# A change to a kernel

A Trainium2 kernel in raw Bass. Each change is traced through the code before it is run; then its result is given, and at the end why.

## The inputs

From the reference program:

~~~python
D_MODEL = 1024
BATCH = 1
SEQ = 512
DEPTH = 1
DEC_BATCH = 8
DEC_SEQ = 4
PAST_LEN = 4096
PAGE_SIZE = 128
HEAD_DIM = 64
NSA_HEADS = 8
NSA_KV_GROUPS = 2
NSA_REP = NSA_HEADS // NSA_KV_GROUPS
NSA_N_BRANCH = 3
CMP_BLOCK = 32
CMP_STRIDE = 16
CMP_SPAN = CMP_BLOCK // CMP_STRIDE
CMP_HIDDEN = 128
SEL_BLOCK = 64
N_SEL = 16
NSA_WINDOW = 512
BLOCKS_PER_PAGE = PAGE_SIZE // SEL_BLOCK
DIL_CONFIGS = ((128, 1), (512, 4), (2048, 16))
N_DIL_GROUPS = 3
DIL_HEADS = 8
SGU_CHUNK = 128
SGU_GROUPS = 8
SGU_WIDTH = SGU_GROUPS * HEAD_DIM
D_FF = 4 * D_MODEL
N_BRANCHES = 3
NSA_Q_W = NSA_HEADS * HEAD_DIM
NSA_KV_W = NSA_KV_GROUPS * HEAD_DIM
DIL_W = DIL_HEADS * HEAD_DIM
COL_SPLITS = (NSA_Q_W, 2 * NSA_N_BRANCH * NSA_KV_W, NSA_N_BRANCH * NSA_HEADS, 3 * N_DIL_GROUPS * DIL_W, 2 * SGU_WIDTH, N_BRANCHES * D_MODEL)
D_IN = sum(COL_SPLITS)
SPLIT_POINTS = tuple(int(c) for c in np.cumsum(COL_SPLITS)[:-1])
BLOCK_Q = 128
SEL_Q_BLOCK = 32
FORCED_SCORE = 1e4
RMS_EPS = 1e-6
~~~

The reference program's inputs, by name, type and shape:

~~~text
x_prompt: float32 [1, 512, 1024]
x_sample: float32 [8, 4, 1024]
cache_cmp_kv: float32 [320, 1, 128, 2, 2, 64]
cache_sel_kv: float32 [320, 1, 128, 2, 2, 64]
cache_win_kv: float32 [8, 1, 512, 2, 2, 64]
cache_dil1_kv: float32 [8, 1, 128, 2, 8, 64]
cache_dil2_kv: float32 [8, 1, 512, 2, 8, 64]
cache_dil3_kv: float32 [8, 1, 2048, 2, 8, 64]
page_table: int32 [8, 32]
norm_mix_g: float32 [1, 1024]
w_in: float32 [1, 1024, 10008]
cmp_pe: float32 [1, 2, 32, 64]
cmp_w1: float32 [1, 2, 2048, 128]
cmp_b1: float32 [1, 2, 128]
cmp_w2: float32 [1, 2, 128, 64]
sgu_ln_g: float32 [1, 512]
sgu_ln_b: float32 [1, 512]
sgu_w: float32 [1, 8, 128, 128]
sgu_b: float32 [1, 8, 128]
w_branch_a: float32 [1, 512, 1024]
w_branch_b: float32 [1, 512, 1024]
w_branch_c: float32 [1, 512, 1024]
w_out: float32 [1, 1024, 1024]
norm_mlp_g: float32 [1, 1024]
w_up: float32 [1, 1024, 4096]
w_down: float32 [1, 4096, 1024]
norm_final_g: float32 [1024]
~~~

## The kernel

This version passes the check below. Parts that the changes do not touch are left out, as marked.

~~~python
from contextlib import ExitStack
import numpy as np
import concourse.bass as bass
from concourse import mybir
F32 = mybir.dt.float32
I32 = mybir.dt.int32
ALU = mybir.AluOpType
ACT = mybir.ActivationFunctionType
AX = mybir.AxisListType
P = 128
D = 1024
KD = D // P
# ... lines 13 to 114 left out
U_KV = U_U + 4
U_DIL = U_KV + 7
U_MIX = U_DIL + 36
U_BR = U_MIX + 24
GP = 8
# ... lines 120 to 123 left out
def weight_stream(w_in, w_a, w_b, w_c, w_out, w_up, w_down):
# ... lines 125 to 141 left out
    for p in range(4):
        for n in range(9):
            unit(U_DIL + 10 * p + n, w_in, 1304 + n * 512 + P * p + np.arange(P))
# ... lines 145 to 147 left out
    for f in range(12):
        two = [P * (2 * (f // 3) + h) + np.arange(P) for h in range(2)]
        for h in range(2):
            u = 2 * f + h
            unit(U_MIX + u if u >= 4 else U_DIL + 10 * u + 9, w_in, at + f % 3 * D + two[h])
# ... lines 153 to 171 left out
        "win_v": win[:, :, 1].reshape(B, 4, P, P).transpose(0, 2, 1, 3),
    }
    k, v = [], []
    for c, dilation in zip(dil, (1, 4, 16)):
        r = min(dilation, S)
        rows = c.reshape(B, 128, dilation, 2, 512)[:, :, :r].transpose(0, 2, 1, 3, 4)
        k.append(rows[:, :, :, 0].reshape(B, r * 128, 4, P).transpose(0, 3, 2, 1))
        v.append(rows[:, :, :, 1].transpose(0, 2, 1, 3))
    out["dil_k0"] = k[0].reshape(B, P, 512)
    out["dil_k12"] = np.stack(k[1:], 1).transpose(0, 3, 1, 2, 4)
    out["dil_v"] = np.concatenate(v, 2)
    return out
class Chain:
    def __init__(self, eng, sem):
        self.eng, self.sem, self.n, self.base, self.per = eng, sem, 0, 0, 0
    def on(self, eng):
        self.eng = eng
        return self
    def link(self, ins):
        self.n += 1
        ins.then_inc(self.sem, 1)
        self.wait()
    def count(self, ins):
        self.n += 1
        ins.then_inc(self.sem, 1)
    def wait(self):
        at = self.base + self.n
        hold(self.eng, self.sem, at)
    def enter(self, turn, per):
        self.start, self.per, self.base = self.n, per, turn * per
    def leave(self, turns):
        got = self.n - self.start
        assert got == self.per, f"a turn of {self.sem} has {got} counts"
        self.n += self.per * (turns - 1)
        self.base = 0
MET = [None, 32]
def hold(eng, sem, value):
    if not isinstance(value, int):
        eng.wait_ge(*MET)
    eng.wait_ge(sem, value)
def trunk(nc, t):
    ctx = ExitStack()
    with ctx:
        def sb(name, shape, stack=ctx, dt=F32):
            return stack.enter_context(nc.sbuf_tensor(name, shape, dt))
        def sem(name):
            return ctx.enter_context(nc.semaphore(name))
        banks = [ctx.enter_context(nc.psum_tensor(f"bank{i}", [P, 512], F32)) for i in range(8)]
        con = sb("con", [P, C_END])
        row = sb("row", [P, R_END])
        norm_g = sb("norm_g", [P, 3, KD])
        hT = sb("hT", [P, KD, NT])
        oaT = sb("oaT", [P, R, NT])
        obT = sb("obT", [P, 4, NT])
        ocT = sb("ocT", [P, 4, NT])
        qaS = sb("qaS", [P, R, NS])
        kvS = sb("kvS", [P, 6, NS])
        qkS = sb("qkS", [P, 4, 9, NS])
        bgate = sb("bgate", [P, 2, 3])
# ... lines 231 to 237 stand in the diff
        MET[0] = sm["const_landed"]
        dve_chain = Chain(None, sm["dve_chain"])
        def ring_slot(wr, u):
            return wr[:, u % RING, :]
        class Track:
            put = 0
        bulk = [("dil3", b) for b in range(B)] + [("dil2", b) for b in range(B)] \
            + [("dil1", b) for b in range(B)] + [("win", b) for b in range(B)]
        sent = {"n": 0}
        def bulk_copies(eng, n):
            for name, b in bulk[sent["n"]:sent["n"] + n]:
# ... lines 249 to 263 stand in the diff
                if u >= RING:
                    sp.wait_ge(sm["w_used"], u - RING + 1)
                sp.dma_start(ring_slot(wr, u), t["w"][u]).then_inc(w_landed[u % RING], 16)
        def unit_landed(eng, u, turn=0, per=0):
            hold(eng, w_landed[u % RING], turn * (per // RING * 16) + 16 * (u // RING + 1))
        LAST_PAGE = t["cmp_pages"].shape[0] - 1
        def page_numbers(engine, at, n):
            return nc.values_load_multi_w_load_instructions(
                pt[0:1, at:at + n], engines=(engine,), min_val=0, max_val=LAST_PAGE,
                skip_runtime_bounds_check_because="the table is clamped on the chip")[1]
        pc = ExitStack()
        w1 = sb("w1", [P, 2, 16, HID], pc)
        w2 = sb("w2", [HID, 2, DH], pc)
        pe_t = sb("pe_t", [P, 2, 16], pc)
        b1 = sb("b1", [HID, 2], pc)
        bias = sb("bias", [HID, 2], pc)
        xk = sb("xk", [P, KD * NT], pc)
        xT = xk[:, :].rearrange("p (k q) -> p k q", k=KD)
        kc = xk[:, 0:B * NSEG].rearrange("p (b n) -> p b n", b=B)
        vc = xk[:, B * NSEG:2 * B * NSEG].rearrange("p (b c n) -> p b c n", b=B, c=2)
        pt = sb("pt", [1, B * PAGES], pc, I32)
        pR = ExitStack()
        p1 = ExitStack()
        p12 = ExitStack()
        wr = sb("wring", [P, RING, UNIT], pR)
        att = sb("att", [P, 5904], pR)
        ht = sb("ht", [P, 3, 4 * HT], pR)
        HH = {"B11": hT[:, 0:4, 0:HT], "T3": hT[:, 0:4, HT:NT], "B21": hT[:, 4:8, 0:HT],
              "B22": hT[:, 4:8, HT:NT]}
        for i, name in enumerate(("T1", "T2", "T4")):
            HH[name] = ht[:, i, :].rearrange("p (k q) -> p k q", k=4)
        att_m = sb("att_m", [P, 2, 6], pR)
        att_d = sb("att_d", [P, 2, 6], pR)
        qaT = sb("qaT", [P, R, SEQ], p12)
        kvT = sb("kvT", [P, 6, SEQ], p12)
        v_nat = sb("v_nat", [P, 2, NI, P], p12)
        gate_n = sb("gate_n", [P, NI, 24], p12)
        newn = sb("newn", [NS, 4, P], p12)
        gate_s = sb("gate_s", [NS, 24], p12)
        def sq(k):
            return oaT[:, k, :] if k < 4 else obT[:, k - 4, :]
        rstd = sb("rstd", [P, NT], p1)
        gate_t = sb("gate_t", [24, NT], p1)
        uT = att[:, 0:4 * NT].rearrange("p (n q) -> p n q", n=4)
        vn = att[:, 4 * NT:4 * NT + (NI + 1) * 512].rearrange("p (i c) -> p i c", i=NI + 1)
        tmp = att[:, 5 * NT + 2560 - NT:5 * NT + 2560]
        tmp2 = att[:, 5 * NT + 2560:6 * NT + 2560]
        mean = sb("mean", [P, 1], p1)
        var = sb("var", [P, NI + 1], p1)
        ln_gb = sb("ln_gb", [P, 2, 512], p1)
        wsT = sb("wsT", [P, 8, P], p1)
        ws4 = sb("ws4", [NS, 8, NS], p1)
        bs = sb("bs", [P, 4, P + NS], p1)
        rcol = sb("rcol", [P, NI + 1], p1)
        s_t_read = sem("t_read")
        s_t_readS = sem("t_readS")
        s_tr_ready = sem("tr_ready")
        s_tr_read = sem("tr_read")
        s_gexp = sem("gate_tanh")
# ... lines 323 to 360 left out
        def t_tile(pe, wr, u, n, turn=0, per=0, m=P):
            unit_landed(pe, u, turn, per)
# ... lines 363 to 372 left out
        with nc.Block() as block:
            @block.sync
            def _(sp):
# ... lines 376 to 394 left out
                load_units(sp, wr, RING, U_DIL - RING)
# ... lines 396 to 401 left out
                sp.dma_start(t["kvT"], kvT[:, :, :]).then_inc(sm["out_done"], 16)
                sp.dma_start(t["kvS"], kvS[:, :, :]).then_inc(sm["out_done"], 16)
                sp.wait_ge(s_v_ready, NI + 1)
                sp.dma_start(t["sgu_v"], vn[0:NS, NI, :]).then_inc(sm["out_done"], 16)
# ... lines 406 to 411 left out
            def _(pool):
                pool.wait_ge(s_sgl, 16 * 9)
                bulk_copies(pool, 4)
            @block.scalar
            def _(act):
                ch = Chain(act, sm["act_chain"])
# ... lines 418 to 467 left out
            def _(dve):
                ch = dve_chain.on(dve)
# ... lines 470 to 501 left out
                for i, at in enumerate(ROWS):
# ... lines 503 to 519 left out
                    dve.tensor_scalar(v, v, mean[0:m, 0:1], None, ALU.subtract).then_inc(s_ln, 1)
# ... lines 521 to 581 left out
            def _(pe):
                pe.wait_ge(sm["const_landed"], 32)
                for k in range(4):
                    if k % 2 == 0:
                        unit_landed(pe, U_V + k // 2)
# ... lines 587 to 595 left out
                for i in ROWS:
                    for k in range(4, KD):
                        if i == ROWS[0] and k % 2 == 0:
                            unit_landed(pe, U_V + k // 2)
# ... lines 600 to 614 left out
                for n in range(15):
# ... lines 616 to 619 left out
                    elif n >= 10:
# ... lines 621 to 765 left out
        class Parts:
# ... lines 767 to 770 left out
            def take(self, n=None):
                n = self.left if n is None else min(n, self.left)
# ... lines 773 to 1022 left out
        with nc.Block() as block:
            @block.sync
            def _(sp):
# ... lines 1026 to 1028 left out
                load_units(sp, wr, U_DIL, RING)
            @block.gpsimd
            def _(pool):
# ... lines 1032 to 1034 left out
                for i in range(2):
                    for b in range(B):
                        pool.dma_start(t["new_win"][b, 512 - S:512, P * i:P * i + P],
                                       newn[S * b:S * b + S, 2 + i, :]).then_inc(sm["store_done"], 16)
                pool.wait_ge(s_rows, 16)
                pool.wait_ge(sm["store_done"], 16 * 2 * B)
# ... lines 1041 to 1080 left out
            def _(dve):
                ch = dve_chain.on(dve)
# ... lines 1083 to 1106 left out
                for n in range(len(PAIRS)):
# ... lines 1108 to 1125 left out
                    elif n < 8:
                        out, x, y = (("T1", "T3", "B11"), ("T2", "B22", "T1"), ("T3", "B22", "T3"),
                                     ("T4", "B21", "T2"))[n // 2]
                        ch.link(dve.tensor_tensor(HH[out], HH[x], HH[y], ALU.subtract))
# ... lines 1130 to 1172 left out
        sum1, sum2 = w1f[:, 3328:3840], att[:, 5120:5632]
        px = att[:, 5632:5632 + HT]
        u2, u3 = con[:, C_MC:C_MC + HT], con[:, C_CMP:C_CMP + HT]
        s_hf = sem("product_ready")
        s_px = sem("first_product_kept")
        s_ps = sem("product_summed")
        s_pw = sem("weights_summed")
# ... lines 1180 to 1185 left out
        DPAIRS = 20 + (GP - 4) // 2
# ... lines 1187 to 1195 left out
        for b in range(STEPS):
            FIRST_GROUP += [FIRST_GROUP[-1] + (5 if b % 4 == 0 else 0) + flip_groups(b) + 1]
        def group_at(b, kind, k):
            at = FIRST_GROUP[b]
            if kind == "turn":
                return at + k
            at += 5 if b % 4 == 0 else 0
            return at + (k if kind == "flip" else flip_groups(b))
        def group_bank(n):
            return banks[4 + n % 2]
        def head(b, hh):
            return att[:, 2560 * (b % 2) + 1280 * hh:2560 * (b % 2) + 1280 * hh + 1280]
        class Fill:
            def __init__(self):
                self.n, self.left = 0, 140
            def step(self, b):
                self.left = 35 if b < 12 else 28 * (DPAIRS - 20) // 4
            def take(self, n=None):
                n = self.left if n is None else min(n, self.left)
                self.left -= n
                self.n += n
                return range(self.n - n, self.n)
        def ends(mults):
            return [(n // 28, DORDER[n // 4 % 7]) for n in mults if n % 4 == 3]
        def product_at(p, n):
            return 7 * p + DORDER.index(n)
        def product_bank(p, n):
            return banks[6 + product_at(p, n) % 2][:, 0:HT]
        def quarters(p):
            a, b = ring_slot(wr, U_DIL + 2 * p), ring_slot(wr, U_DIL + 2 * p + 1)
            return a[:, 0:512], a[:, 512:1024], b[:, 0:512], b[:, 512:1024]
        def unit_home(s):
            if s >= 40:
                return dq2[:, 0, s - 40, :]
            return obT[:, 3, :] if s % 10 == 9 else dq2[:, s // 10 % 2, s % 10, :]
        def gate_of(s):
            return s - 36 if s >= 40 else s // 10
        def is_gate(s):
            return s >= 40 or s % 10 == 9
        def products_pe(pe, mults):
            for m in mults:
                p, n, k = m // 28, DORDER[m // 4 % 7], m % 4
                q = m // 4
                if k == 0:
                    if n == 1:
                        for u in range(2):
                            unit_landed(pe, U_DIL + 2 * p + u)
                    if n in (6, 7, 5, 3):
                        pe.wait_ge(s_pw, 4 * p + {6: 3, 7: 2, 5: 1, 3: 4}[n])
                    if q >= 2:
                        pb, nb = (q - 2) // 7, DORDER[(q - 2) % 7]
                        if nb == 1:
                            pe.wait_ge(s_px, pb + 1)
                        else:
                            pe.wait_ge(s_ps, 7 * pb + DREAD[nb])
                a11, a12, a21, a22 = quarters(p)
                w, x = {1: (a11, "B11"), 2: (a12, "B21"), 3: (a12, "B22"), 4: (a22, "T4"),
                        5: (sum1, "T1"), 6: (sum2, "T2"), 7: (a21, "T3")}[n]
                mm = pe.matmul(product_bank(p, n), w[:, P * k:P * k + P], HH[x][:, k, :],
# ... lines 1255 to 1275 stand in the diff
                    act.wait_ge(s_hf, product_at(p, 1) + 1)
                    if p:
                        act.wait_ge(s_ps, 7 * (p - 1) + 2)
                    act.activation(px, product_bank(p, 1), ACT.Copy).then_inc(s_px, 1)
                if n == 3:
                    for u in range(2):
                        s = 2 * p + u
                        if is_gate(s):
                            act.wait_ge(s_ps, 7 * p + 7)
                            act.activation(unit_home(s), unit_home(s), ACT.Tanh, scale=0.5
                                           ).then_inc(s_gt, 1)
        def sums_dve(dve, mults):
            for p, n in ends(mults):
                if n == 1:
                    continue
                a, b = unit_home(2 * p), unit_home(2 * p + 1)
                at, x = 7 * p, product_bank(p, n)
                dve.wait_ge(s_hf, product_at(p, n) + 1)
                if n == 2:
                    s = 2 * p
                    if s % 10 == 0 and 20 <= s < 40:
                        dve.wait_ge(s_st[s // 10 % 2], 16 * (s // 20))
                    elif s >= 40:
# ... lines 1299 to 1305 stand in the diff
                    dve.wait_ge(s_ps, at + 2)
                    dve.tensor_tensor(u3, x, u2, ALU.add).then_inc(s_ps, 1)
                elif n == 4:
                    s = 2 * p + 1
                    if s < 40 and s % 10 == 9 and s > 10:
                        g = gate_of(s) - 1
                        dve.wait_ge(s_gs[g % 2], 32 + 16 * (g // 2))
                    dve.wait_ge(s_ps, at + 3)
                    dve.tensor_tensor(b[:, 0:HT], x, u3, ALU.add).then_inc(s_ps, 1)
# ... lines 1315 to 1325 stand in the diff
            t, i, w, wc, first, nt = step_of(b)
            if i == 0:
                projected(pe, t, 6)
            if b:
                pe.wait_ge(s_sr, NBLOCKS + 2 * b)
            q = dq2[:, t % 2]
            for m, g in ((0, 1), (2, 2)):
                for hh in range(2):
                    r = slice(hh * DH, hh * DH + DH)
                    last = pe.matmul(banks[m + hh][:, 0:w], q[r, g, i * P:i * P + P], q[r, 3 + g, 0:w],
                                     start=True, stop=True)
            last.then_inc(s_sc, 1)
        def scores_c_pe(pe, b):
            t, i, w, wc, first, nt = step_of(b)
            pe.wait_ge(s_sr, NBLOCKS + 2 * b + 1)
            q = dq2[:, t % 2]
            for hh in range(2):
                r = slice(hh * DH, hh * DH + DH)
                last = pe.matmul(banks[hh][:, 0:wc], q[r, 0, i * P:i * P + P],
                                 q[r, 3, first * P:i * P + P], start=True, stop=True)
            last.then_inc(s_sc, 1)
        def group_free_pe(pe, n):
            if n >= 2:
                pe.wait_ge(s_fa, GROUPS2 + n - 1)
        def turn_pe(pe, b, k):
            t, n = b // 4, group_at(b, "turn", k)
            projected(pe, t, 9)
            group_free_pe(pe, n)
            if k < 3:
                for i in range(NI):
                    last = pe.transpose(group_bank(n)[:, i * P:i * P + P],
                                        dq2[:, t % 2, 6 + k, i * P:i * P + P], ident)
            else:
                for m in range(4 if k == 3 else 2):
                    last = pe.transpose(group_bank(n)[0:NS, m * P:m * P + P],
                                        dq2[:, t % 2, 3 + 4 * (k - 3) + m, SEQ:NT], ident)
            last.then_inc(s_fl, 1)
        def turn_act(act, b, k):
            t, n = b // 4, group_at(b, "turn", k)
            act.wait_ge(s_fl, GROUPS2 + n + 1)
            if k < 3:
                act.activation(dv3[:, k, :], group_bank(n)[:, :], ACT.Copy).then_inc(s_fa, 1)
                return
            if k == 3 and t:
                act.wait_ge(s_nd, 96 * t)
            m = 4 if k == 3 else 2
            act.activation(newd[:, 4 * (k - 3):4 * (k - 3) + m, :].rearrange("p n c -> p (n c)"),
                           group_bank(n)[0:NS, 0:m * P], ACT.Copy).then_inc(s_fa, 1)
        def flip3_pe(pe, b, k):
            t, i, w, wc, first, nt = step_of(b)
            n = group_at(b, "flip", k)
            tiles = range(4 * k, min(4 * k + 4, 2 * nt))
            pe.wait_ge(s_prob, NBLOCKS + 2 * b + (1 if tiles[-1] < nt else 2))
            group_free_pe(pe, n)
            for m in tiles:
                hh, c = m // nt, m % nt
                last = pe.transpose(group_bank(n)[:, (m % 4) * P:(m % 4) * P + P],
                                    head(b, hh)[:, c * P:c * P + P], ident)
            last.then_inc(s_fl, 1)
# ... lines 1385 to 1421 left out
                    ins = dve.tensor_tensor(head(b, hh)[:, at:at + n], banks[bank + hh][:, 0:n], m,
                                            ALU.add)
                    if hh and g < 2:
                        ins.then_inc(s_sr, 1)
                    else:
                        ch.count(ins)
        def max3_dve(dve, ch, b, hh):
            n = P * step_of(b)[5]
            dve.wait_ge(s_sr, NBLOCKS + 2 * b + 2)
            ch.wait()
            m = att_m[:, b % 2, hh:hh + 1]
            ch.link(dve.tensor_reduce(m, head(b, hh)[:, 0:n], AX.X, ALU.max))
            dve.tensor_scalar(m, m, -SCALE, None, ALU.mult).then_inc(s_mx, 1)
        def exp3_act(act, b, hh):
            x = head(b, hh)[:, 0:P * step_of(b)[5]]
            act.wait_ge(s_mx, NBLOCKS + 2 * b + hh + 1)
            act.activation(x, x, ACT.Exp, scale=SCALE, bias=att_m[:, b % 2, hh:hh + 1],
                           accum_out=att_d[:, b % 2, hh:hh + 1]).then_inc(s_exp, 1)
        def norm3_dve(dve, ch, b, hh):
            x, d = head(b, hh)[:, 0:P * step_of(b)[5]], att_d[:, b % 2, hh:hh + 1]
            dve.wait_ge(s_exp, NBLOCKS + 2 * b + hh + 1)
            ch.link(dve.reciprocal(d, d))
            dve.tensor_scalar(x, x, d, None, ALU.mult).then_inc(s_prob, 1)
        with nc.Block() as block:
            @block.sync
            def _(sp):
                def store_gate(g):
                    s = 10 * g + 9 if g < 4 else 36 + g
                    sp.wait_ge(s_gt, g + 1)
                    sp.dma_start(t["scr_gates"][g], unit_home(s)).then_inc(s_gs[g % 2], 16)
                def store_turn(p):
                    projected(sp, p, 9)
                    sp.dma_start(t["dilT"][p], dq2[:, p % 2, 3:9, 0:SEQ]).then_inc(s_st[p % 2], 16)
                    store_gate(p)
                def store_new(p):
                    sp.wait_ge(s_fa, GROUPS2 + group_at(4 * p, "turn", 4) + 1)
                    for g in range(3):
                        w = WINS[g]
                        for kv in range(2):
                            sp.dma_start(
                                t[f"new_dil{g + 1}"].rearrange(
                                    "b w (k p c) -> b w k p c", k=2, p=4)[:, w - S:w, kv, p, :],
                                newd[:, 3 * kv + g, :]).then_inc(s_nd, 16)
                for p in range(3, DPAIRS):
                    sp.wait_ge(s_hf, 7 * (p - 3) + 7)
                    for u in range(2):
                        u = U_DIL + 2 * p + u
                        sp.dma_start(ring_slot(wr, u), t["w"][u]).then_inc(w_landed[u % RING], 16)
                    if p % 5 == 3 and p > 3:
                        store_turn((p - 8) // 5)
                    if p % 5 == 4 and p > 4:
                        store_new((p - 9) // 5)
                store_turn(3)
                store_new(3)
                for g in range(4, GP):
                    store_gate(g)
                for i in range(2):
                    sp.wait_ge(s_st[i], 32)
                    sp.wait_ge(s_gs[i], 16 + 16 * GP // 2)
# ... lines 1481 to 1487 stand in the diff
                keeps_act(act, fill.take(120))
                for hh in range(2):
                    exp3_act(act, 0, hh)
                keeps_act(act, fill.take())
                for b in range(STEPS):
                    fill.step(b)
                    keeps_act(act, fill.take(4))
                    if b % 4 == 0:
                        for k in range(5):
                            turn_act(act, b, k)
                            keeps_act(act, fill.take(1))
                    for k in range(flip_groups(b)):
                        flip3_act(act, b, k)
                        keeps_act(act, fill.take(2))
                    keeps_act(act, fill.take(2))
                    if b + 1 < STEPS:
                        for hh in range(2):
                            exp3_act(act, b + 1, hh)
                    values3_act(act, b)
                    keeps_act(act, fill.take())
            @block.vector
# ... lines 1509 to 1516 stand in the diff
                mask3_dve(dve, ch, 0, (0,))
                for hh in range(2):
                    max3_dve(dve, ch, 0, hh)
                    sums_dve(dve, fill.take(8))
                for hh in range(2):
                    norm3_dve(dve, ch, 0, hh)
                    sums_dve(dve, fill.take(4))
                sums_dve(dve, fill.take())
                for b in range(STEPS):
                    fill.step(b)
                    more = b + 1 < STEPS
                    g = flip_groups(b)
                    if more:
                        mask3_dve(dve, ch, b + 1, (1, 2))
                    sums_dve(dve, fill.take(4))
                    if b % 4 == 0:
                        p = b // 4
                        projected(dve, p, 9)
                        ch.count(dve.tensor_copy(qkS[:, p, :, :], dq2[:, p % 2, :, SEQ:NT]))
                        sums_dve(dve, fill.take(5))
                    sums_dve(dve, fill.take(2))
                    if more:
                        mask3_dve(dve, ch, b + 1, (0,))
                        max3_dve(dve, ch, b + 1, 0)
                    sums_dve(dve, fill.take(g))
                    if more:
                        max3_dve(dve, ch, b + 1, 1)
                    sums_dve(dve, fill.take(g))
                    if more:
                        norm3_dve(dve, ch, b + 1, 0)
                    sums_dve(dve, fill.take(4))
                    if more:
                        norm3_dve(dve, ch, b + 1, 1)
                    sums_dve(dve, fill.take())
                dve.wait_ge(s_hf, 7 * DPAIRS)
                ch.count(dve.tensor_tensor(HH["T3"], HH["B22"], HH["T3"], ALU.subtract))
            @block.tensor
            def _(pe):
                fill = Fill()
                products_pe(pe, fill.take(92))
                scores_ab_pe(pe, 0)
                products_pe(pe, fill.take(12))
                scores_c_pe(pe, 0)
                products_pe(pe, fill.take())
                for b in range(STEPS):
                    fill.step(b)
                    more = b + 1 < STEPS
                    if more:
                        scores_ab_pe(pe, b + 1)
                    products_pe(pe, fill.take(4))
                    if b % 4 == 0:
                        for k in range(5):
                            turn_pe(pe, b, k)
                            products_pe(pe, fill.take(1))
                    for k in range(flip_groups(b)):
                        flip3_pe(pe, b, k)
                        products_pe(pe, fill.take(2))
                        if k == 0 and more:
                            scores_c_pe(pe, b + 1)
# ... lines 1576 to 1584 left out
        NQ = 4
# ... lines 1586 to 1664 left out
        def quad_landed(eng, n):
            for who in range(2):
                got = sum(quad_shares(m)[who] for m in range(n % NQ, n + 1, NQ))
                if quad_shares(n)[who]:
                    eng.wait_ge(s_ql[n % NQ][who], 16 * got)
        def quad_read(eng, n):
            name, gg, c = QUADS[n]
            if name == "win_k":
                eng.wait_ge(s_w, gg + 1)
            elif name == "sel":
                eng.wait_ge(s_s, 8 * gg + c + 1)
            elif name == "sel_v":
                eng.wait_ge(s_e, 10 * gg + c + 1)
            elif name == "win_v":
                eng.wait_ge(s_e, 10 * gg + 9)
            elif name == "dil_k":
                eng.wait_ge(s_ds, 9 * gg + c + 1)
            else:
                eng.wait_ge(s_dvv, 10 * gg + c + 1)
        def load_quad(eng, engine, who, n):
# ... lines 1685 to 1687 left out
            if n >= NQ:
                quad_read(eng, n - NQ)
            slot = ring[:, n % NQ, :, :]
            done = s_ql[n % NQ][who]
            if name in ("sel", "sel_v"):
                kv = int(name == "sel_v")
                for j in (2 * who, 2 * who + 1):
                    pages = page_numbers(engine, (GB * gg + j) * PAGES + 4 * c, 4)
                    for i, page in enumerate(pages):
                        eng.dma_start(
                            slot[:, j, P * i:P * i + P],
                            t["sel_pages"][bass.ds(page, 1), :, P * kv:P * kv + P].rearrange(
                                "o p n -> (o p) n")).then_inc(done, 16)
# ... lines 1701 to 1704 left out
            elif name == "win_v":
                src = t["win_v"][b].rearrange("j p c n -> p j (c n)")
            elif name == "dil_v":
                src = t["dil_v"][b, :, c, :].rearrange("j p n -> p j n")
            elif c == 0:
# ... lines 1710 to 1712 left out
            eng.dma_start(slot, src).then_inc(done, 16)
# ... lines 1714 to 1745 left out
        def select_dve(dve, ch, gg):
# ... lines 1747 to 1766 left out
            ch.link(dve.tensor_scalar(sc[:, :], sc[:, :], TAKEN, 1.0, ALU.is_equal, ALU.subtract))
# ... lines 1768 to 1876 left out
        def flip_pe(pe, gg, k):
# ... lines 1878 to 1882 left out
            elif at == 2:
# ... lines 1884 to 2013 left out
        def gate_pe(pe, halves):
            for h in halves:
# ... lines 2016 to 2020 left out
                elif h == GATES_K:
# ... lines 2022 to 2041 left out
        with nc.Block() as block:
# ... lines 2043 to 2101 left out
            def _(dve):
                ch = dve_chain.on(dve)
# ... lines 2104 to 2206 left out
        def stream_landed(eng, x):
            s = x % 6
            eng.wait_ge(w_landed[s], 16 * (-(-(U_MIX + GP - s) // RING) + x // 6 + 1))
# ... lines 2210 to 2218 left out
        def weights6(f):
            a11, a12, a21, a22 = parts(12 + 2 * f, 2, f)
            s = [ws[:, f % 2, i, :] for i in range(3)]
            return {"A11": a11, "A12": a12, "S3": a21, "A22": a22, "S1": s[0], "S2": s[1], "S4": s[2]}
# ... lines 2223 to 2231 left out
        def input_sum(dve, b, n):
            out, x, y = {"T1": ("T1", "T3", "B11"), "T2": ("T2", "B22", "T1"),
                         "T3": ("T3", "B22", "T3"), "T4": ("T4", "B21", "T2")}[n]
            return dve.tensor_tensor(b[out], b[x], b[y], ALU.subtract)
        def weight_sum(dve, w, n):
            out, x, y, op = (("S1", "S3", "A22", ALU.add), ("S2", "S1", "A11", ALU.subtract),
                             ("S3", "A11", "S3", ALU.subtract), ("S4", "A12", "S2", ALU.subtract))[n]
# ... lines 2239 to 2244 left out
        def made6(eng, at, n):
            if n == 3:
                eng.wait_ge(s_bu, at + 1)
            else:
                eng.wait_ge(s_bm, 6 * at + ORDER.index(n) + 1)
        def sum_of_squares_pe(pe, hf, bank, added, ready, done):
# ... lines 2251 to 2255 left out
            mm.then_inc(done, 1)
        def residual_dve(dve, x, p, p1, scale, s_done, base, made, kept, s_last):
# ... lines 2258 to 2275 left out
            if s_last is not None:
# ... lines 2277 to 2290 left out
            if s_last is not None:
# ... lines 2292 to 2298 left out
            if s_last is not None:
# ... lines 2300 to 2304 left out
            if s_last is not None:
# ... lines 2306 to 2323 left out
        with nc.Block() as block:
# ... lines 2325 to 2357 left out
            def _(dve):
                ch = dve_chain.on(dve)
                def weight_sum6(f, n):
# ... lines 2361 to 2365 left out
                    elif n in (1, 3):
# ... lines 2367 to 2413 left out
            def _(pe):
# ... lines 2415 to 2425 left out
                for f in range(4):
# ... lines 2427 to 2429 left out
                    for o, n in enumerate(ORDER):
# ... lines 2431 to 2433 left out
                        elif o == 0 and f > 1:
                            pe.wait_ge(s_bs, 11 * (f - 1))
                        elif o == 1:
                            pe.wait_ge(s_bk, f)
                        elif o > 1:
# ... lines 2439 to 2481 left out
        def weight_tiles(v):
            a11, a12, a21, a22 = parts(U7 + 2 * v, 2, v)
            s = ws[:, v % 2, :, :]
            return {"A11": a11, "A12": a12, "S3": a21, "A22": a22, "S1": s[:, 0, :], "S2": s[:, 1, :],
                    "S4": s[:, 2, :]}
        def pair_landed(eng, v):
            for x in range(U7 + 2 * v, U7 + 2 * v + 2):
                stream_landed(eng, x)
# ... lines 2490 to 2504 left out
        with nc.Block() as block:
            @block.sync
            def _(sp):
# ... lines 2508 to 2511 left out
                for hf in range(2):
                    for m in range(2 if hf == 0 else 4):
                        n = 4 if hf == 0 else 2
                        sp.wait_ge(sm["h_ready"], 3 * KD + KD * hf + n * m + n)
                        sp.dma_start(t["yT"][:, n * m:n * m + n, HT * hf:HT * hf + HT],
                                     hT[:, n * m:n * m + n, HT * hf:HT * hf + HT]
                                     ).then_inc(sm["out_done"], 16)
# ... lines 2519 to 2546 left out
            def _(dve):
                ch = dve_chain.on(dve)
                def weight_sum7(v, n):
# ... lines 2550 to 2553 left out
                    elif n in (1, 3):
# ... lines 2555 to 2660 left out
            def _(pe):
# ... lines 2662 to 2668 left out
                                           stop=(k == KD - 1))
                            if k == KD - 1:
                                mm.then_inc(s_pr if u + hf < 2 else s_u7, 1)
                for i in range(1, 16):
                    w = weight_tiles(i)
                    pair_landed(pe, i)
                    for o, n in enumerate(ORDER):
                        if i == 1:
                            if o >= 3:
                                pe.wait_ge(s_ar, AR + FIRST.index(o - 3) + 1)
                        elif o == 1:
                            pe.wait_ge(s_ar, kept(i - 1))
                        elif o > 1:
                            pe.wait_ge(s_rd, up_read(i - 1, SEVEN[ORDER[o - 1]]))
                        elif i > 2:
                            pe.wait_ge(s_rd, up_read(i - 2, 7))
                        if n in (6, 7, 3):
                            pe.wait_ge(s_wt, WT + 4 * (i - 1) + {6: 2, 7: 3, 3: 4}[n])
                        if i == 1 and n in (6, 7, 4):
                            pe.wait_ge(s_th, {6: 2, 7: 4, 4: 4}[n])
                        a, b = FACTORS[n]
                        product(pe, prod_bank7(i, n), w[a], H[b], 4, True, True
                                ).then_inc(s_pr if n != 3 else s_u7, 1)
                for jp in range(4):
                    for g in range(4):
                        v = 16 + 4 * jp + g
                        w = weight_tiles(v)
                        pair_landed(pe, v)
                        for o, n in enumerate(ORDER):
                            if g == 0:
                                if o == 1:
                                    pe.wait_ge(s_ar, kept(15 + jp))
                                elif o == 0 and jp < 2:
                                    pe.wait_ge(s_rd, up_read(14 + jp, 7))
                                elif o == 0:
                                    pe.wait_ge(s_dr, DR + 11 * (jp - 2) + 11)
                                elif jp == 0:
                                    pe.wait_ge(s_rd, up_read(15, SEVEN[ORDER[o - 1]]))
                                else:
                                    pe.wait_ge(s_dr, DR + 11 * (jp - 1) + ELEVEN[ORDER[o - 1]])
                            if jp == 0 and o == 0:
                                pe.wait_ge(s_at, at_sums(4 * g + 3))
                            if n in (6, 7, 3):
                                pe.wait_ge(s_wt, WT + 4 * (v - 1) + {6: 2, 7: 3, 3: 4}[n])
                            a, b = FACTORS[n]
                            mm = product(pe, prod_bank7(16 + jp, n), w[a], TB[g, b], 4, g == 0,
                                         g == 3)
                            if o == 6:
                                mm.then_inc(s_u7, 1)
                            elif g == 3:
                                mm.then_inc(s_dp, 1)
                            if v == 31 and n in (5, 3):
                                hf = 0 if n == 5 else 1
                                sum_of_squares_pe(pe, hf, banks[hf][:, 0:HT], (s_xa, 10), (s_xl6, 2 + hf + 1),
                                                  sm["ss_ready"])
        p7.close()
        p6.close()
        with nc.Block() as block:
            @block.sync
# ... lines 2728 to 2734 stand in the diff
_SCRATCH = [("scr_gates", (24, P, NT)), ("scr_gate", (B, G, S, R, 3)), ("scr_v", (NS, 2, P))]
_IN = [("xT", (P, KD, NT)), ("con", (P, C_END)), ("row", (P, R_END)), ("norm_g", (P, 3, KD)),
       ("w", (N_UNITS, P, UNIT)), ("ln_g", (1, 512)), ("ln_b", (1, 512)), ("wsT", (P, 8, P)),
       ("ws4", (NS, 8, NS)), ("bs", (2, 4, P + NS)),
       ("w1", (P, 2, 16, HID)), ("w2", (HID, 2, DH)), ("pe_t", (P, 2, 16)), ("b1", (HID, 2)),
       ("page_table", (1, B * PAGES)), ("cmp_pages", (320, P, 256)), ("sel_pages", (320, P, 256)),
       ("win_k", (B, P, 512)), ("win_v", (B, P, 4, P)), ("dil_k0", (B, P, 512)),
       ("dil_k12", (B, 4, 2, P, 512)), ("dil_v", (B, P, 9, 512)),
       ("cache_win", (B, 512, 256)), ("cache_dil1", (B, 128, 1024)), ("cache_dil2", (B, 512, 1024)),
       ("cache_dil3", (B, 2048, 1024))]
DEBUG = []
def kernel(x_prompt, x_sample, cache_cmp_kv, cache_sel_kv, cache_win_kv, cache_dil1_kv,
           cache_dil2_kv, cache_dil3_kv, page_table, norm_mix_g, w_in, cmp_pe, cmp_w1, cmp_b1,
           cmp_w2, sgu_ln_g, sgu_ln_b, sgu_w, sgu_b, w_branch_a, w_branch_b, w_branch_c, w_out,
           norm_mlp_g, w_up, w_down, norm_final_g):
    import concourse.bacc as _bacc
    from concourse.bass_utils import run_bass_kernel_spmd as _run
    f = lambda a: np.asarray(a)
    x = np.concatenate([f(x_prompt)[0], f(x_sample).reshape(NS, D)], 0)
    con, row = shape_constants()
    a = {
        "xT": x.reshape(NT, KD, P).transpose(2, 1, 0),
        "con": con, "row": row,
        "norm_g": np.stack([f(norm_mix_g)[0], f(norm_mlp_g)[0], f(norm_final_g)]
                           ).reshape(3, KD, P).transpose(2, 0, 1),
        "w": weight_stream(f(w_in)[0], f(w_branch_a)[0], f(w_branch_b)[0], f(w_branch_c)[0],
                           f(w_out)[0], f(w_up)[0], f(w_down)[0]),
        "ln_g": f(sgu_ln_g), "ln_b": f(sgu_ln_b),
        "wsT": f(sgu_w)[0].transpose(2, 0, 1),
        "ws4": np.tile(f(sgu_w)[0, :, :S, :S].transpose(2, 0, 1), (B, 1, B)),
        "bs": np.concatenate([f(sgu_b)[0], np.tile(f(sgu_b)[0, :, :S], (1, B))], 1
                             ).reshape(4, 2, P + NS).transpose(1, 0, 2),
        "w1": f(cmp_w1)[0].reshape(2, 16, P, HID).transpose(2, 0, 1, 3),
        "w2": f(cmp_w2)[0].transpose(1, 0, 2),
        "pe_t": f(cmp_pe)[0].reshape(2, 16, P).transpose(2, 0, 1),
        "b1": f(cmp_b1)[0].T,
        **sample_caches(f(cache_cmp_kv)[:, 0], f(cache_sel_kv)[:, 0], f(cache_win_kv)[:, 0],
                        [f(c)[:, 0] for c in (cache_dil1_kv, cache_dil2_kv, cache_dil3_kv)]),
        "page_table": f(page_table).reshape(1, B * PAGES),
        "cache_win": f(cache_win_kv).reshape(B, 512, 256),
        "cache_dil1": f(cache_dil1_kv).reshape(B, 128, 1024),
        "cache_dil2": f(cache_dil2_kv).reshape(B, 512, 1024),
        "cache_dil3": f(cache_dil3_kv).reshape(B, 2048, 1024),
    }
    nc = _bacc.Bacc("TRN2", target_bir_lowering=False, num_devices=1)
    t, arrays = {}, {}
    for name, shape in _IN:
        v = np.ascontiguousarray(a[name])
        assert v.shape == shape, (name, v.shape, shape)
        arrays[f"in_{name}"] = v
        t[name] = nc.dram_tensor(f"in_{name}", shape, mybir.dt.from_np(v.dtype),
                                 kind="ExternalInput").ap()
    for name, shape in _OUTS:
        t[name] = nc.dram_tensor(f"out_{name}", shape, F32, kind="ExternalOutput").ap()
    for name, shape in _SCRATCH:
        t[name] = nc.dram_tensor(name, shape, F32, kind="Internal").ap()
    for name in DEBUG:
        t["dbg_" + name] = nc.dram_tensor("dbg_" + name, (P, 4, NT), F32, kind="ExternalOutput").ap()
    trunk(nc, t)
# ... lines 2794 to 2809 left out
~~~

## The check

Each version is built for the chip and then run in the instruction-level simulator with its race detector on. The run must end, and the outputs must be finite and agree with the reference within bounds. A version can fail by a data race, a semaphore race, a deadlock, NaN or inf, wrong values, a read of memory that it has not written, or a refusal by the build. The simulator fills memory that was never written with NaN and refuses most reads of bytes that still belong to an earlier tile.

## Change 1, to the kernel above

~~~diff
--- before.py
+++ after.py
@@ -231,7 +231,7 @@
         ident = con[:, C_ID:C_ID + P]
         ones = con[:, C_ONE:C_ONE + P]
         names = ("const_landed g_landed sq_ready ss_ready std_ready h_ready w_used "
-                 "dve_chain act_chain bulk_done out_done store_done".split())
+                 "dve_chain act_chain bulk_done bulk_done_odd out_done store_done".split())
         sm = {n: sem(n) for n in names}
         x_landed = [sem(f"input_landed{k}") for k in range(KD)]
         w_landed = [sem(f"w_landed{i}") for i in range(RING)]
@@ -249,15 +249,16 @@
                 src, dst = t["cache_" + name], t["new_" + name]
                 w, c = src.shape[1], src.shape[2]
                 n_el = (w - S) * c
-                if sent["n"] and sent["n"] % 2 == 0:
-                    eng.wait_ge(sm["bulk_done"], 16 * sent["n"])
+                done = sm["bulk_done" if sent["n"] % 2 == 0 else "bulk_done_odd"]
+                if sent["n"] >= 2:
+                    eng.wait_ge(done, 16 * (sent["n"] // 2))
                 m = {"dil3": 73, "dil2": 16, "dil1": 4, "win": 4}[name]
                 eng.dma_start(
                     dst[b, 0:w - S, :].rearrange("w c -> (w c)").rearrange(
                         "(m a n) -> a m n", a=16, m=m),
                     src[b, S:w, :].rearrange("w c -> (w c)").rearrange(
                         "(m a n) -> a m n", a=16, m=m),
-                ).then_inc(sm["bulk_done"], 16)
+                ).then_inc(done, 16)
                 sent["n"] += 1
         def load_units(sp, wr, u0, n):
             for u in range(u0, u0 + n):
@@ -1255,21 +1256,19 @@
                                start=(k == 0), stop=(k == 3))
                 if k == 3:
                     mm.then_inc(s_hf, 1)
-        def weights_dve(dve, p, n):
-            if p == DPAIRS:
-                return
+        def weights_pool(pool, p):
             a11, a12, a21, a22 = quarters(p)
-            if n == 0:
-                for u in range(2):
-                    unit_landed(dve, U_DIL + 2 * p + u)
-                dve.tensor_tensor(sum1, a21, a22, ALU.add).then_inc(s_pw, 1)
-                dve.tensor_tensor(a21, a11, a21, ALU.subtract).then_inc(s_pw, 1)
-            elif n == 1:
-                dve.wait_ge(s_pw, 4 * p + 1)
-                dve.tensor_tensor(sum2, sum1, a11, ALU.subtract).then_inc(s_pw, 1)
-            else:
-                dve.wait_ge(s_pw, 4 * p + 3)
-                dve.tensor_tensor(a12, a12, sum2, ALU.subtract).then_inc(s_pw, 1)
+            for u in range(2):
+                unit_landed(pool, U_DIL + 2 * p + u)
+            if p:
+                pool.wait_ge(s_hf, product_at(p - 1, 5) + 1)
+            pool.tensor_tensor(sum1, a21, a22, ALU.add).then_inc(s_pw, 1)
+            pool.wait_ge(s_pw, 4 * p + 1)
+            pool.tensor_tensor(a21, a11, a21, ALU.subtract).then_inc(s_pw, 1)
+            pool.tensor_tensor(sum2, sum1, a11, ALU.subtract).then_inc(s_pw, 1)
+            pool.wait_ge(s_pw, 4 * p + 3)
+            pool.wait_ge(s_hf, product_at(p, 2) + 1)
+            pool.tensor_tensor(a12, a12, sum2, ALU.subtract).then_inc(s_pw, 1)
         def keeps_act(act, mults):
             for p, n in ends(mults):
                 if n == 1:
@@ -1299,7 +1298,6 @@
                         dve.wait_ge(s_st[0], 32)
                     dve.wait_ge(s_px, p + 1)
                     dve.tensor_tensor(a[:, 0:HT], x, px, ALU.add).then_inc(s_ps, 1)
-                    weights_dve(dve, p, 2)
                 elif n == 6:
                     dve.tensor_tensor(u2, x, px, ALU.add).then_inc(s_ps, 1)
                 elif n == 7:
@@ -1315,11 +1313,9 @@
                 elif n == 5:
                     dve.tensor_tensor(b[:, HT:NT], x, u3, ALU.add).then_inc(s_ps, 1)
                     dve.tensor_tensor(u2, x, u2, ALU.add).then_inc(s_ps, 1)
-                    weights_dve(dve, p + 1, 0)
                 else:
                     dve.wait_ge(s_ps, at + 6)
                     dve.tensor_tensor(a[:, HT:NT], x, u2, ALU.add).then_inc(s_ps, 1)
-                    weights_dve(dve, p + 1, 1)
         def projected(eng, t, units):
             eng.wait_ge(s_ps, 7 * (5 * t + (3 if units == 6 else 5)))
         def scores_ab_pe(pe, b):
@@ -1481,7 +1477,10 @@
                 sp.wait_ge(s_nd, 96 * 4)
             @block.gpsimd
             def _(pool):
-                bulk_copies(pool, len(bulk) - sent["n"])
+                for p in range(DPAIRS):
+                    weights_pool(pool, p)
+                    k = (1 - p % 2 if p < 8 else 2 if p < 12 else 3)
+                    bulk_copies(pool, min(k, len(bulk) - sent["n"]))
             @block.scalar
             def _(act):
                 fill = Fill()
@@ -1509,8 +1508,6 @@
             def _(dve):
                 ch = dve_chain.on(dve)
                 fill = Fill()
-                weights_dve(dve, 0, 0)
-                weights_dve(dve, 0, 1)
                 sums_dve(dve, fill.take(92))
                 mask3_dve(dve, ch, 0, (1, 2))
                 sums_dve(dve, fill.take(12))
@@ -2728,7 +2725,8 @@
             def _(sp):
                 sp.wait_ge(sm["out_done"], 48 + 16 * 6)
                 sp.wait_ge(sm["store_done"], 256)
-                sp.wait_ge(sm["bulk_done"], 16 * sent["n"])
+                for name in ("bulk_done", "bulk_done_odd"):
+                    sp.wait_ge(sm[name], 16 * (sent["n"] // 2))
 _OUTS = [("yT", (P, KD, NT)), ("kvT", (P, 6, SEQ)), ("kvS", (P, 6, NS)), ("dilT", (4, P, 6, SEQ)),
          ("new_win", (B, 512, 256)), ("new_dil1", (B, 128, 1024)), ("new_dil2", (B, 512, 1024)),
          ("new_dil3", (B, 2048, 1024)), ("sgu_v", (NS, 512))]
~~~

### Trace

1. Hunks in order.
- names: one more semaphore, `bulk_done_odd`.
- `bulk_copies`: even copies count on `bulk_done`, odd ones on `bulk_done_odd`. The wait moves from every second copy to every copy from the third on.
- `weights_dve` goes and `weights_pool` comes. It touches `sum1`, `sum2`, ring quarters a11..a22, `s_pw`, `w_landed` and `s_hf`.
- `sums_dve`: three calls to the weight sums go (n = 2, 5, 3).
- gpsimd body: a loop over DPAIRS with weight sums, then k copies.
- vector body: the two opening calls go.
- last block: the wait on bulk copies is split in two.

2. Bulk counts. B = 8, so `bulk` holds 32 entries. For copy n the wait is `16 * (n // 2)` on its own semaphore.
- n = 2 waits `bulk_done` 16, and copy 0 alone has counted there. n = 3 waits odd 16, from copy 1.
- n = 17 waits odd 128, from the eight odd copies 1..15. n = 31 waits odd 240, from fifteen.
- Each wait equals everything issued on that semaphore, so no two DMAs in flight share one. The Trainium skill's DMA page asks for that under "Why a DMA increments its semaphore by 16".

3. Are all 32 issued? Four go out in the first block.
- DPAIRS = 20 + (8-4)//2 = 22. For p = 0..7, `1 - p % 2` gives 1,0,1,0,...: 4 copies, 8 in total.
- p = 8..11 give 2 each: 16.
- p = 12..16 give 3 each: 31. p = 17 gives min(3, 1) = 1: 32. p = 18..21 give 0, an empty slice.
- The last block waits 16 * 16 = 256 on each name, and sixteen even and sixteen odd copies reach exactly that. `sent["n"]` is final when that line is built.

4. Product order. The DORDER definition is left out. `sums_dve` counts `s_ps` as n=2 to 1, n=6 to 2, n=7 to 3 (it waits at+2), n=4 to 4 (waits at+3), n=5 to 5 and 6, and n=3 to 7 (waits at+6). With product 1 kept first, the order is 1,2,6,7,4,5,3. So product_at(p,2) = 7p+1 and product_at(p,5) = 7p+5.

5. `weights_pool` at p = 0.
- It waits for both units and writes `sum1` (s_pw 1).
- It waits 1, then writes a21 = a11 - a21 (2). The earlier read of a21 by the `sum1` instruction is finished.
- It writes sum2 = sum1 - a11 (3), with `sum1` complete.
- It waits 3 and s_hf >= 2, then writes a12 (4). Product 2, the reader of the unmodified a12, has finished.
- PE waits are {6:3, 7:2, 5:1, 3:4}: product 6 reads `sum2` after 3, product 7 reads a21 after 2, product 5 reads `sum1` after 1, product 3 reads the new a12 after 4. The numbering of the four sums is unchanged.

6. Middle trip, p = 10. `sum1` is overwritten after s_hf >= 7*9+5+1 = 69, so product 5 of pair 9 has read it. `sum2` was last read by product 6 of pair 9, position 2, earlier in PE order; matmuls complete in program order as the tensor page states. Pool's own a12 sum of pair 9 also read `sum2`. Is it finished before the new `sum2`? The wait s_pw >= 41 needs all forty earlier counts plus the new `sum1`, so it is. The new `sum1` against the old read by the `sum2` instruction: the wait 4*9+3 = 39 came in between.

7. Could a count on `s_pw` stand in for another? All counts now come from Pool. a21 and `sum2` are issued without a wait between them, and so are a12 of p and `sum1` of p+1. The GPSIMD page says a core starts N+1 only after its share of N and completion needs all eight, so N+1 cannot complete before N. Counts climb in order. The page's warning about Pool reading another core's partitions does not bite: each dependent pair is elementwise on the same partitions and also has a wait.

8. Ring slots. The loads for p >= 3 wait `s_hf` 7(p-3)+7. That count is product 3 of pair p-3, which waited s_pw 4(p-3)+4, the last Pool access of that pair. Pool's `unit_landed` is also passed by then, so the next count on that `w_landed` slot cannot be confused with its wait. At p = 21 the units landed after pair 18 ended, and the total of `s_pw` is 88, the same as the removed code gave.

9. Cycle search. Pool for p waits on product 5 of p-1, which needs s_pw 4(p-1)+1, already issued. a12 waits product 2 of p; products 1 and 2 have no `s_pw` wait. Product 6 needs `sum2`, issued ahead of the wait for product 2. Product 3 needs a12. Bulk waits depend on earlier copies only. No ring of waits closes.

10. What did DVE lose? The removed calls carried `unit_landed` and `s_pw` waits. The remaining DVE sums read PSUM, px, u2 and u3 and write u2, u3 and unit homes, never the ring.
- Is u2 at n=6 of pair p+1 safe from its read at n=3 of pair p? n=6 waits its `s_hf`, and PE's product at position 1 had waited `s_ps` of n=3 (q-2), so yes.
- u3 is rewritten at n=7, behind the same chain. u2 rewritten at n=5 follows the at+3 wait of n=4, and the read at n=3 waits at+6.

11. Legality. The new Pool operands are F32 SBUF slices: `sum1` in w1f, `sum2` at att 5120:5632, past the heads that end at 5120, and ring slots. None is PSUM. At p = 0 the first writes come at the start of a block, as the DVE ones did, behind the same block boundary. One more semaphore against the 256 on the core, of which some are reserved: the full count is left out, and the printed names are fewer.

12. Forecast. The riskiest new access is Pool overwriting a12 and `sum1` while PE streams products. `pool.wait_ge(s_hf, product_at(p, 2) + 1)` and `pool.wait_ge(s_hf, product_at(p - 1, 5) + 1)` close both. The bulk totals match at 256 and no wait cycle was found, so the version is expected to pass.

Verdict before the run: it passes the check (chance of passing: 88 in 100).

### Result

The version passed the check. It also gave the right result on a Trainium2 chip.

## Why change 1 passed

A near version failed with a semaphore race:

~~~text
SemaphoreRace: Pool (I-6092) waits for semaphore $109 bulk_done >= 80, which can be met by Pool (I-6026) (incremented it to 80) and also by Pool (I-6070) (incremented it to 112): on hardware the wait may pass after either.
~~~

From that version to this one:

~~~diff
--- before.py
+++ after.py
@@ -232,5 +232,5 @@
         ones = con[:, C_ONE:C_ONE + P]
         names = ("const_landed g_landed sq_ready ss_ready std_ready h_ready w_used "
-                 "dve_chain act_chain bulk_done out_done store_done".split())
+                 "dve_chain act_chain bulk_done bulk_done_odd out_done store_done".split())
         sm = {n: sem(n) for n in names}
         x_landed = [sem(f"input_landed{k}") for k in range(KD)]
@@ -245,13 +245,12 @@
             + [("dil1", b) for b in range(B)] + [("win", b) for b in range(B)]
         sent = {"n": 0}
-        def bulk_copies(eng, n, trail=None):
+        def bulk_copies(eng, n):
             for name, b in bulk[sent["n"]:sent["n"] + n]:
                 src, dst = t["cache_" + name], t["new_" + name]
                 w, c = src.shape[1], src.shape[2]
                 n_el = (w - S) * c
-                if trail is not None:
-                    eng.wait_ge(sm["bulk_done"], 16 * (sent["n"] - trail))
-                elif sent["n"] and sent["n"] % 2 == 0:
-                    eng.wait_ge(sm["bulk_done"], 16 * sent["n"])
+                done = sm["bulk_done" if sent["n"] % 2 == 0 else "bulk_done_odd"]
+                if sent["n"] >= 2:
+                    eng.wait_ge(done, 16 * (sent["n"] // 2))
                 m = {"dil3": 73, "dil2": 16, "dil1": 4, "win": 4}[name]
                 eng.dma_start(
@@ -260,5 +259,5 @@
                     src[b, S:w, :].rearrange("w c -> (w c)").rearrange(
                         "(m a n) -> a m n", a=16, m=m),
-                ).then_inc(sm["bulk_done"], 16)
+                ).then_inc(done, 16)
                 sent["n"] += 1
         def load_units(sp, wr, u0, n):
@@ -1482,5 +1481,5 @@
                     weights_pool(pool, p)
                     k = (1 - p % 2 if p < 8 else 2 if p < 12 else 3)
-                    bulk_copies(pool, min(k, len(bulk) - sent["n"]), 2)
+                    bulk_copies(pool, min(k, len(bulk) - sent["n"]))
             @block.scalar
             def _(act):
@@ -2727,5 +2726,6 @@
                 sp.wait_ge(sm["out_done"], 48 + 16 * 6)
                 sp.wait_ge(sm["store_done"], 256)
-                sp.wait_ge(sm["bulk_done"], 16 * sent["n"])
+                for name in ("bulk_done", "bulk_done_odd"):
+                    sp.wait_ge(sm[name], 16 * (sent["n"] // 2))
 _OUTS = [("yT", (P, KD, NT)), ("kvT", (P, 6, SEQ)), ("kvS", (P, 6, NS)), ("dilT", (4, P, 6, SEQ)),
          ("new_win", (B, 512, 256)), ("new_dil1", (B, 128, 1024)), ("new_dil2", (B, 512, 1024)),
~~~

The easiest break is the throttle on Pool's cache copies. The near version counted all of them on `bulk_done` and, in this block, waited `16 * (sent["n"] - trail)` with `trail` 2. For copy 7 that is 80, while seven issued copies can bring 112. The refused wait of I-6092 is likely that one. The message names I-6026 at 80 and I-6070 at 112, so the wait does not say which copy has landed.

Here the semaphore alternates, and `eng.wait_ge(done, 16 * (sent["n"] // 2))` asks for every increment already issued on it. Copy 7 waits `bulk_done_odd` 48, after copies 1, 3 and 5, while copy 6 counts on `bulk_done`. Two copies may still be in flight, but never on one semaphore. The last block waits 16 * 16 = 256 on each name. The race rule comes from the message. The Trainium skill's DMA page agrees: DMAs in flight on one semaphore can fill each other's count.

The moved weight sums hold by `pool.wait_ge(s_hf, product_at(p - 1, 5) + 1)` before `sum1`, `pool.wait_ge(s_hf, product_at(p, 2) + 1)` before `a12`, and the unchanged `s_pw` numbering that PE waits on.

The trace in hindsight. The forecast was right. Step 2 decided it: each wait equals all that was issued on its own semaphore. Step 3's totals recount to 32 copies and 256 on each name.

Step 7 is false where it says "a12 of p and `sum1` of p+1" are issued "without a wait between them". Two `unit_landed` calls and `pool.wait_ge(s_hf, product_at(p - 1, 5) + 1)` stand between, besides any bulk wait. The in-order count on `s_pw` still holds.

Step 4 inferred the product order, since the DORDER line is left out, and steps 5, 6 and 10 rest on it. Step 11 left the semaphore total open; the build's acceptance settles it.

To carry over. When DMAs are throttled so that some stay in flight, check for each wait that every increment on that semaphore which it does not count is ordered after the wait or after the increments it counts. When in-place sums move to another engine, check a wait on the last reader before each overwrite.
